# A change to a kernel

A Trainium2 kernel in raw Bass. Each change is traced through the code before it is run; then its result is given, and at the end why.

## The inputs

From the reference program:

~~~python
D_MODEL = 1024
BATCH = 1
SEQ = 512
DEPTH = 1
DEC_BATCH = 8
DEC_SEQ = 8
PAST_LEN = 1024
PAGE_SIZE = 128
HEAD_DIM = 64
N_Q_HEADS = 8
N_KV_HEADS = 2
GQA_GROUP = N_Q_HEADS // N_KV_HEADS
ATTN_WIDTH = N_Q_HEADS * HEAD_DIM
WINDOW = 128
ATTN_BLOCK = WINDOW
ROPE_THETA = 10000.0
N_GMLP_HEADS = 8
GMLP_HEAD_DIM = 64
GMLP_WIDTH = N_GMLP_HEADS * GMLP_HEAD_DIM
CHUNK = 128
MIX_WIDTH = ATTN_WIDTH + GMLP_WIDTH
Q_END = ATTN_WIDTH
K_END = Q_END + N_KV_HEADS * HEAD_DIM
V_END = K_END + N_KV_HEADS * HEAD_DIM
GU_END = V_END + GMLP_WIDTH
IN_WIDTH = GU_END + GMLP_WIDTH
N_MEM = 256
MEM_HEADS = 4
MEM_HEAD_DIM = 64
MEM_WIDTH = MEM_HEADS * MEM_HEAD_DIM
PEER_HEADS = 8
N_KEYS = 128
N_EXPERTS = N_KEYS * N_KEYS
PEER_TOPK = 16
D_KEY = 256
D_HALF = D_KEY // 2
PEER_BLOCK = 128
EPS = 1e-6
NEG_INF = -1e30
kernel_name = 'hymba_swa_sgu_peer_decode_step'
~~~

The reference program's inputs, by name, type and shape:

~~~text
x_prompt: float32 [1, 512, 1024]
x_sample: float32 [8, 8, 1024]
mem_prompt: float32 [1, 256, 1024]
cache_swa_k: float32 [1, 8, 128, 2, 64]
cache_swa_v: float32 [1, 8, 128, 2, 64]
cache_mem_k: float32 [1, 8, 256, 4, 64]
cache_mem_v: float32 [1, 8, 256, 4, 64]
g_mix: float32 [1, 1024]
w_in: float32 [1, 1024, 1792]
attn_sinks: float32 [1, 8]
g_sgu: float32 [1, 8, 64]
w_spatial: float32 [1, 8, 128, 128]
b_spatial: float32 [1, 8, 128]
g_attn_out: float32 [1, 512]
g_gmlp_out: float32 [1, 512]
w_out: float32 [1, 1024, 1024]
g_cross: float32 [1, 1024]
g_mem: float32 [1, 1024]
w_cq: float32 [1, 1024, 256]
w_mk: float32 [1, 1024, 256]
w_mv: float32 [1, 1024, 256]
w_co: float32 [1, 256, 1024]
g_ffn: float32 [1, 1024]
w_peer_q: float32 [1, 1024, 2048]
peer_sub_keys: float32 [1, 8, 2, 128, 128]
peer_u: float32 [1, 16384, 1024]
peer_v: float32 [1, 16384, 1024]
g_final: float32 [1024]
~~~

## The kernel

This version passes the check below. Parts that the changes do not touch are left out, as marked.

~~~python
from contextlib import ExitStack
import numpy as np
import concourse.bass as bass
from concourse import mybir
F32 = mybir.dt.float32
BF16 = mybir.dt.bfloat16
U32 = mybir.dt.uint32
ALU = mybir.AluOpType
ACT = mybir.ActivationFunctionType
AX_X = mybir.AxisListType.X
P = 128
D = 1024
KD = D // P
TILES = 5
NTOK = TILES * P
SAMPLES, SAMPLE_LEN = 8, 8
NS = SAMPLES * SAMPLE_LEN
PAST = 1024
HD = 64
HEADS, KV, GROUP = 8, 2, 4
NMEM = 256
MHEADS = 4
PHEADS, NKEYS, TOPK = 8, 128, 16
EPS = 1e-6
NEG = -1e30
LOWEST = -3.4028235e38
BLOCKS = 4 + 4 * PHEADS
SLOT_PHASES = ((0, (0, 1, 2, 3, 4)), (10, (0, 1, 2, 3, 4, 5)), (30, (0, 1, 2, 3, 4, 5, 7)),
               (140, (0, 1, 2, 3, 4, 5)), (270, tuple(range(9))))
WCO_BACK = 200
ROW = 2 * D
DIAGS = 6
HALF = 64
INW = 1792
CHUNKS = ((0, 512), (512, 768), (768, 1280), (1280, 1792))
ORDER = (1, 0, 2, 3, 4)
W_ORDER = [0, 4, 3, 2, 6, 1, 5, 7]
NTH = [ORDER.index(t) + 1 for t in range(TILES)]
def shape_tables():
# ... lines 40 to 44 left out
    t["eps"] = np.full((P, 1), EPS)
    t["iota"] = np.broadcast_to(np.arange(TOPK), (P, TOPK))
    seq, head, tok = r // 32, (r // 8) % 4, r % 8
    t["headsel"] = (head[:, None] == np.arange(4)[None]) * 1.0
# ... lines 49 to 71 left out
def laid_out(x):
# ... lines 73 to 87 left out
    t["gains"] = np.concatenate(cols + [bias, np.tile(bias[0:8], (16, 1))], axis=1)
# ... lines 89 to 94 left out
def hybrid_step(nc, I, O):
    ctx = ExitStack()
    with ctx:
        def sb(name, n, dt=F32):
            return ctx.enter_context(nc.sbuf_tensor(name, [P, n], dt))
        def sem(name):
            return ctx.enter_context(nc.semaphore(name))
        x_res = sb("x_res", TILES * D)
        A = sb("A", 16384)
        R = sb("R", 30272)
        ident = sb("ident", P)
        band = sb("band", 2 * P)
        eps = sb("eps", 1)
        iota = sb("iota", TOPK)
        headsel = sb("headsel", 4)
        gather = sb("gather", 2 * P)
# ... lines 111 to 116 left out
        ps = ctx.enter_context(nc.psum_tensor("ps", [P, 8 * 512], F32))
        def bank(n, w=512):
            return ps[:, n * 512:n * 512 + w]
        def v3(ap, a):
            return ap.rearrange("p (a b) -> p a b", a=a)
        def xr(t):
            return x_res[:, t * D:(t + 1) * D]
        LO, HI, ALL = slice(0, HALF), slice(HALF, P), slice(0, P)
        BOTH = v3(bank(7), 2)
        NEXT = v3(bank(6), 2)
        def quarter(n):
            return bank(7 - n // 2)[:, n % 2 * 256:(n % 2 + 1) * 256]
        def attn_rows(t):
            return LO if t == 0 else ALL
        def gate_rows(t):
            return HI if t == 0 else ALL
        def width(t):
            return NS if t == 0 else P
# ... lines 135 to 142 left out
        def w_pq(h):
            n = W_ORDER.index(h)
            return v3(A[:, n * ROW:(n + 1) * ROW], KD)
# ... lines 146 to 158 left out
        PROJ = (8192, 12288, 13952, 15616, 8192)
        def q_rows(t):
            return R[:, PROJ[t]:PROJ[t] + 512]
        def k_rows(t):
            return R[:, PROJ[t] + 512:PROJ[t] + 640]
        def v_rows_of(t):
            a = 8832 if t == 0 else 27904 + (t - 1) * P
            return R[:, a:a + P]
        def gu_rows(t):
            a = PROJ[t] + (768 if t in (0, 4) else 640)
            return R[:, a:a + 512]
        def gv_rows(t):
            a = PROJ[t] + (1280 if t in (0, 4) else 1152)
            return R[:, a:a + 512]
# ... lines 173 to 186 left out
        def M(t):
            a = 19456 + (t - 2) * D
            return v3(R[:, a:a + D], KD)
        w_cq2 = v3(R[:, 20480:22528], KD)
        def xn(t):
            a = 22528 + t % 2 * D
            return R[:, a:a + D]
# ... lines 194 to 198 left out
        def tile_T(t):
            return T0 if t == 0 else T1 if t == 1 else M(t)
        def qT_of(t):
            return qT_one if t == 1 else M(t)[:, 0:4]
        def expert_T(t):
            return T0 if t == 0 else T1 if t % 2 else M(2)
        mkT = v3(R[:, 26112:26624], 2)
        OU = R[:, 26624:27136]
# ... lines 207 to 212 left out
        def kT_of(t):
            return kT0 if t == 0 else R[:, 27392 + (t - 1) * P:27392 + t * P]
        def qcT(t):
            a = 27136 if t == 1 else 27392 + (t - 2) * 256
            return v3(R[:, a:a + 256], 2)
# ... lines 218 to 279 left out
        h_std, h_rows, h_tr, h_T = (sem(n) for n in ("h_std", "h_rows", "h_tr", "h_T"))
        n_std, n_rows, n_tr, n_T = (sem(n) for n in ("n_std", "n_rows", "n_tr", "n_T"))
        p_std, p_rows, p_tr, p_T, p_q, p_qo = (sem(n) for n in ("p_std", "p_rows", "p_tr", "p_T", "p_q", "p_qo"))
        wo_done, x1_out = sem("wo_done"), sem("x1_out")
# ... lines 284 to 294 left out
        pq_q, pq_qo, pq_t, pq_to, pq_s, pq_so = (sem(n) for n in ("pq_q", "pq_qo", "pq_t", "pq_to", "pq_s", "pq_so"))
        best_ready, gexp_ready, idx_ready = sem("best_ready"), sem("gexp_ready"), sem("idx_ready")
        landed = [sem(f"landed{i}") for i in range(len(slots))]
        gate_ready = sem("gate_ready")
        u_used, v_used = sem("u_used"), sem("v_used")
        gelu_ready, coef_ready, diag_ready, acc_added = (
            sem(n) for n in ("gelu_ready", "coef_ready", "diag_ready", "acc_added"))
        fin_std, fin_y = sem("fin_std"), sem("fin_y")
        block = ctx.enter_context(nc.Block())
        G_MIX, G_MEM, G_MRG, G_CRS = range(4)
        def chain_of(eng, s):
            state = [0]
            def count(ins):
                ins.then_inc(s, 1)
                state[0] += 1
            def hold():
                eng.wait_ge(s, state[0])
            def chain(ins):
                count(ins)
                hold()
            return chain, count, hold
        def tile_of(b):
            return (b + 4) // 8
        def tile_end(t):
            return TOPK * (8 * t + 4)
        def starts_tile(b):
            return b == 0 or b % 8 == 4
        def slot_table():
            last = {}
            for g in range(BLOCKS * TOPK):
                held = max((p for p in SLOT_PHASES if p[0] <= g), key=lambda p: p[0])[1]
                n = min(held, key=lambda i: (last.get(i, -1), held.index(i)))
                last[n] = g
                yield n
        slot_of = list(slot_table())
        def arrivals(g):
            return 16 * slot_of[:g + 1].count(slot_of[g])
        def held_by(g):
            return max((e for e in range(g) if slot_of[e] == slot_of[g]), default=None)
        PREP_AT = {1: -1, 2: 122, 3: 204, 4: 236}
        QUERY_AT = {1: 5, 2: 134, 3: 212, 4: 244}
        CROSS_AT = {1: 8, 2: 138, 3: 216, 4: 248}
        FFN_AT = {1: 28, 2: 158, 3: 237, 4: 16 * 23 + 2}
        UNIT_AT = (22, 29, 36, 43, 50, 57)
        OUT_AT = (75, 79, 83, 89, 93, 97, 103, 107, 111, 117, 121, 125)
        def query_at(s):
            return (s - 2) * TOPK + (8 if s in (4, 12) else 0)
        def query_steps(g):
            return [(s, g - query_at(s)) for s in range(BLOCKS) if 0 <= g - query_at(s) < 2 * TOPK]
        def units():
            return ((2 + u // 2, u % 2, u, at) for u, at in enumerate(UNIT_AT))
        def heads_in(r):
            return (2 * r, 2 * r + 1, 4 + 2 * r, 5 + 2 * r)
        def out_tile(n):
            return 2 + n % 3 if n < 9 else (2, 3, 4)[n - 9]
        def x1_ready(t):
            return 8 + t
        PIECES = ((LO, LO, 0, 0), (HI, HI, 1, 0), (LO, HI, 0, 1), (HI, LO, 1, 1))
        FINAL_SLOT = {18: 0, 19: 1, 21: 2, 29: 3}
        @block.sync
        def _(sp):
            def load(dst, src, s):
                sp.dma_start(dst, src).then_inc(s, 16)
            load(gains[:, :], I["gains"][:, :], ld_gains)
            for i in range(2):
                k = slice(4 * i, 4 * i + 4)
                load(mem_T[:, k], v3(I["memT"][:, :], KD)[:, k], ld_memT[i])
                load(w_mkv[:, k], v3(I["w_mkv"][:, :], KD)[:, k], ld_wmkv[i])
            def load_xT(t):
                src = I["x_sampleT"] if t == 0 else I["x_promptT"][:, (t - 1) * D:t * D]
                load(tile_T(t), v3(src, KD), ld_xT[t])
            def load_win(c):
                a, b = CHUNKS[c]
                load(w_in[c], v3(I["w_in"][:, KD * a:KD * b], KD), ld_win[c])
            def load_wpq(h):
                n = W_ORDER.index(h)
                load(w_pq(h), v3(I["w_pq"][:, n * ROW:(n + 1) * ROW], KD), ld_wpq[h % 4])
            load_xT(1)
            load_win(0)
            load(eps[:, :], I["tab_eps"][:, :], ld_tab)
            load(xr(1), I["x_prompt"][0, 0:P, :], ld_x[1])
            load(rot, v3(I["tab_rot"][:, :], TILES), ld_rot)
            for c in range(1, 4):
                load_win(c)
            load_xT(0)
            flat = I["x_sample"].rearrange("a b d -> (a b) d")
            load(xr(0)[LO], flat, ld_x[0])
            load(xr(0)[HI], flat, ld_x[0])
# ... lines 383 to 475 left out
        def _(pool):
            def small(dst, src):
                pool.dma_start(dst, src).then_inc(ld_small, 16)
# ... lines 479 to 481 left out
            pool.memset(q_bd, 0.0).then_inc(qbd_zero, 1)
            for b in range(BLOCKS):
                pool.wait_ge(idx_ready, b + 1)
                for k in range(TOPK):
                    g = b * TOPK + k
                    if held_by(g) is not None:
                        pool.wait_ge(v_used, held_by(g) + 1)
# ... lines 489 to 505 left out
        def _(act):
# ... lines 507 to 509 left out
            def mem_norm():
                act.wait_ge(ld_mem, 16)
                for j in range(2):
                    count(act.activation(junk[j], mem_x[:, j, :], ACT.Square, accum_out=ss_m[:, j:j + 1]))
                hold()
                act.activation(ss_m, ss_m, ACT.Sqrt, bias=eps[:, 0:1], scale=1.0 / D).then_inc(m_std, 1)
            def mix_norm(t):
                act.wait_ge(ld_x[t], 16 if t in (1, 2) else 32)
                chain(act.activation(junk[0], xr(t), ACT.Square, accum_out=ss_x[:, t:t + 1]))
                act.activation(ss_x[:, t:t + 1], ss_x[:, t:t + 1], ACT.Sqrt, bias=eps[:, 0:1], scale=1.0 / D)\
                   .then_inc(x_std, 1)
            def mem_out(j):
                act.wait_ge(mkv_done, j + 1)
                act.wait_ge(m_rstd, 1)
                act.activation(mk[:, j, :], bank(4 + j)[:, 0:256], ACT.Copy, scale=rs_m[:, j:j + 1]).then_inc(mkv_out, 1)
                act.activation(mv[:, j, :], bank(4 + j)[:, 256:512], ACT.Copy, scale=rs_m[:, j:j + 1]).then_inc(mkv_out, 1)
            def gates_out(t):
                act.wait_ge(pgu_done, NTH[t])
                if t == ORDER[0]:
                    act.wait_ge(mkv_done, 2)
                act.wait_ge(x_rstd, NTH[t])
                r = gate_rows(t)
                act.activation(gu_rows(t)[r], bank(2)[r], ACT.Gelu, scale=rs_x[r, t:t + 1]).then_inc(gu_out, 1)
# ... lines 533 to 541 left out
            def gating_std(t):
                act.wait_ge(gv_ssq, t + 1)
                r = gate_rows(t)
                act.activation(gv_ss[r], gv_ss[r], ACT.Sqrt, bias=eps[r, 0:1], scale=1.0 / HD).then_inc(gv_std, 1)
            def qkT_evac(t):
                act.wait_ge(qkT_done, t + 1)
                if t == 0:
                    act.activation(kT0, bank(4)[:, 256:256 + NS], ACT.Copy).then_inc(qkT_out, 1)
                    act.activation(qT_s, v3(bank(4)[:, 0:256], 4), ACT.Copy).then_inc(qkT_out, 1)
                else:
                    act.activation(kT_of(t), bank(6)[:, 0:P], ACT.Copy).then_inc(qkT_out, 1)
                    act.activation(qT_of(t), v3(bank(4), 4), ACT.Copy).then_inc(qkT_out, 1)
            def half_norm(t):
                act.wait_ge(sgu_out, t + 1)
                chain(act.activation(gv_rows(t), gu_rows(t), ACT.Square, accum_out=ss_g[:, t:t + 1]))
                act.activation(ss_g[:, t:t + 1], ss_g[:, t:t + 1], ACT.Sqrt, bias=eps[:, 0:1], scale=1.0 / 512)\
                   .then_inc(h_std, 1)
            def row_norm(t, to, done, n_ss):
                r = attn_rows(t)
                chain(act.activation(to[r], xr(t)[r], ACT.Square, accum_out=n_ss[r, t:t + 1]))
                act.activation(n_ss[r, t:t + 1], n_ss[r, t:t + 1], ACT.Sqrt, bias=eps[r, 0:1], scale=1.0 / D)\
                   .then_inc(done, 1)
# ... lines 564 to 636 left out
            act.activation(T0, v3(bank(7), KD), ACT.Copy).then_inc(f_out, 1)
            half_norm(4)
            act.wait_ge(attn_out, 2)
            chain(act.activation(pT_one.rearrange("p a b -> p (a b)")[:, 0:512], o_one, ACT.Square,
                                 accum_out=ss_a[:, 1:2]))
            act.activation(ss_a[:, 1:2], ss_a[:, 1:2], ACT.Sqrt, bias=eps[:, 0:1], scale=1.0 / 512).then_inc(n_std, 1)
            def queries_out(s):
                act.wait_ge(pq_q, s + 1)
                act.activation(q_sb, bank(4)[:, 0:256], ACT.Copy).then_inc(pq_qo, 1)
            def queriesT_out(s):
                act.wait_ge(pq_t, s + 1)
                act.activation(qT_sb, v3(bank(5)[:, 0:256], 2), ACT.Copy).then_inc(pq_to, 1)
            def scores_out(s):
                act.wait_ge(pq_s, s + 1)
                if s > 0:
                    act.wait_ge(best_ready, s)
                act.activation(ss, v3(bank(5)[:, 256:512], 2), ACT.Copy).then_inc(pq_so, 1)
            def gates(s, m):
                act.wait_ge(best_ready, s + 1)
                act.activation(gate[:, m, :], bestv, ACT.Exp, bias=negtop, accum_out=esum).then_inc(gexp_ready, 1)
            queries_out(0)
            queriesT_out(0)
            scores_out(0)
            act.wait_ge(gvn_out, TILES)
            act.activation(mv_l, mv, ACT.Copy).then_inc(mv_moved, 1)
            gates(0, 0)
            def prep(t, step):
                if step == 0:
                    act.wait_ge(*((x1_out, 2) if t == 1 else (o_add, x1_ready(t))))
                    if t == 2:
                        act.wait_ge(u_used, 4 * TOPK)
                    if t > 2:
                        act.wait_ge(l_pv, t)
                    to = xn(1) if t == 1 else xn(0) if t == 2 else U_s.rearrange("p a b -> p (a b)")
                    row_norm(t, to, p_std, ss_c)
                elif step == 3:
                    act.wait_ge(p_q, t + 1)
                    act.activation(qcT(t), v3(bank(0 if t == 2 else 2)[:, 0:256], 2), ACT.Copy).then_inc(p_qo, 1)
            act.wait_ge(sgu_out, TILES)
            prep(1, 0)
            queries_out(1)
            queriesT_out(1)
            scores_out(1)
            def ffn(t, part):
                if part == 0:
                    act.wait_ge(l_add, 2 * t)
                    if t >= 2:
                        act.wait_ge(u_used, tile_end(t - 2))
                    row_norm(t, xn(t), f_std, ss_f)
                elif part in (5, 8):
                    h = (part - 5) // 3
                    act.wait_ge(f_tr, 2 * t + h)
                    act.activation(expert_T(t)[:, 4 * h:4 * h + 4, :], v3(bank(6), 4), ACT.Copy).then_inc(f_out, 1)
            def cross(t, step):
                if step == 4:
                    act.wait_ge(l_max, t + 1)
                    for i in range(MHEADS):
                        src = (BOTH if i < 2 else NEXT)[:, i % 2, :]
                        ins = act.activation(U_s[:, i, :], src, ACT.Exp, bias=nmx[:, i:i + 1], scale=0.125,
                                             accum_out=rs[:, i:i + 1])
                    ins.then_inc(l_exp, 1)
                elif step == 8:
                    act.wait_ge(l_pT, t + 1)
                    act.activation(U_p[:, 0:4, :], v3(bank(7), 4), ACT.Copy).then_inc(l_pTo, 1)
                    act.activation(U_p[:, 4:8, :], v3(bank(6), 4), ACT.Copy)\
                       .then_inc(l_pTo, 1)
                elif step == 15:
                    act.wait_ge(l_oT, t + 1)
                    act.activation(oT_l, BOTH[:, :, 0:P], ACT.Copy).then_inc(l_oTo, 1)
            def unit(t, r, u, step):
                if step == 4:
                    act.wait_ge(a_max, u + 1)
                    for i in range(4):
                        act.activation(U_s[:, i, :], U_s[:, i, :], ACT.Exp, bias=nmx[:, 4 + i:5 + i],
                                       accum_out=rs[:, 4 + i:5 + i])
                    act.activation(es[:, 4:8], es[:, 4:8], ACT.Exp).then_inc(a_exp, 1)
                elif step == 8:
                    act.wait_ge(a_pT, u + 1)
                    act.wait_ge(*((a_pv, u) if u > 0 else (l_pv, 2)))
                    act.activation(U_p[:, 0:4, :], v3(bank(7), 4), ACT.Copy).then_inc(a_pTo, 1)
                    act.activation(U_p[:, 4:8, :], v3(bank(6), 4), ACT.Copy)\
                       .then_inc(a_pTo, 1)
                elif step == 13 and r == 1:
                    act.wait_ge(a_o, 2 * (t - 1))
                    chain(act.activation(U_p[:, 0:4, :], v3(OU, 4), ACT.Square, accum_out=ss_a[:, t:t + 1]))
                    act.activation(ss_a[:, t:t + 1], ss_a[:, t:t + 1], ACT.Sqrt, bias=eps[:, 0:1], scale=1.0 / 512)\
                       .then_inc(n_std, 1)
            def diagonal(b, k):
                g = b * TOPK + k
                col = slice(k, k + 1)
                act.wait_ge(u_used, g + 1)
                act.activation(hgelu[:, b % 2, col], hdot[:, b % 2, col], ACT.Gelu).then_inc(gelu_ready, 1)
                if k == 0:
                    act.wait_ge(gate_ready, b + 1)
                act.wait_ge(gelu_ready, g + 1)
                act.activation(coef[:, b % 2, col], gate[:, b % 4, col], ACT.Copy, scale=hgelu[:, b % 2, col])\
                   .then_inc(coef_ready, 1)
                if g >= DIAGS:
                    act.wait_ge(v_used, g - DIAGS + 1)
                act.wait_ge(coef_ready, g + 1)
                act.activation(diag[:, g % DIAGS, :], fold[:, 0:HALF], ACT.Copy, scale=coef[:, b % 2, col])\
                   .then_inc(diag_ready, 1)
            def final(t):
                act.wait_ge(acc_added, t + 1)
                spare = expert_T(1 if t == 3 else 2)
                chain(act.activation(spare, v3(xr(t), KD), ACT.Square, accum_out=stat[:, 64 + t:65 + t]))
                act.activation(stat[:, 64 + t:65 + t], stat[:, 64 + t:65 + t], ACT.Sqrt, bias=eps[:, 0:1],
                               scale=1.0 / D).then_inc(fin_std, 1)
            act.wait_ge(ld_ffn, 32)
            for b in range(BLOCKS):
                for k in range(TOPK):
                    g = b * TOPK + k
                    for n, step in query_steps(g):
                        if step == 9 and n > 1:
                            queries_out(n)
                        if step == 11 and n > 1:
                            queriesT_out(n)
                        if step == 13 and n > 1:
                            scores_out(n)
                        if step == 21:
                            gates(n, n % 4)
                    if k == 9 and b in FINAL_SLOT:
                        final(FINAL_SLOT[b])
                    diagonal(b, k)
                    for t, at in CROSS_AT.items():
                        cross(t, g - at)
                    for t, r, u, at in units():
                        unit(t, r, u, g - at)
                    for t in PREP_AT:
                        if g == PREP_AT[t]:
                            prep(t, 0)
                        if g == QUERY_AT[t] + 2 + (t > 1):
                            prep(t, 3)
                    for t, at in FFN_AT.items():
                        ffn(t, g - at)
            final(TILES - 1)
        @block.vector
        def _(dve):
            chain, _, _ = chain_of(dve, chain_v)
            def gains_of(g, a, b, w):
                return gains[:, g * KD + a:g * KD + b].unsqueeze(2).broadcast_to([P, b - a, w])
            def sample_sinks():
                dve.wait_ge(ld_small, 32)
                dve.wait_ge(ld_late, 80)
                for kv in range(KV):
                    ins = dve.tensor_tensor(tmp[:, kv * 4:kv * 4 + 4], sinks[:, kv * 4:kv * 4 + 4], headsel[:, :],
                                            ALU.mult)
                chain(ins)
                chain(dve.tensor_reduce(sinks_s[:, :], v3(tmp[:, 0:8], 2), AX_X, ALU.add))
            def mask_gating():
                dve.wait_ge(ld_gating, 16 * 19)
                dve.wait_ge(x_std, 3)
                dve.tensor_tensor(wsp, wsp, triu.unsqueeze(1).broadcast_to([P, HEADS, P]), ALU.mult)
                for h in range(HEADS):
                    ins = dve.tensor_tensor(w_smp[:, h, :].rearrange("p (b r) -> p b r", b=16),
                                            blocks.rearrange("p (b r) -> p b r", b=16),
                                            w8[:, h, :].unsqueeze(1).broadcast_to([P, 16, 8]), ALU.mult)
                ins.then_inc(w_masked, 1)
            def gained(x, g, w):
                return dve.tensor_tensor(x, x, gains_of(g, 0, KD, w), ALU.mult)
# ... lines 797 to 806 left out
                def ang(a, b, heads):
                    return rot[rows, t, a:b].unsqueeze(1).broadcast_to([nr, heads, b - a])
# ... lines 809 to 822 left out
            def mix_gain(t):
                dve.wait_ge(ld_xT[t], 16 if t < 3 else 32)
                gained(tile_T(t), G_MIX, width(t)).then_inc(xg_ready, 1)
            def mix_scale(t):
                dve.wait_ge(x_std, NTH[t])
                dve.reciprocal(rs_x[:, t:t + 1], ss_x[:, t:t + 1]).then_inc(x_rstd, 1)
                dve.wait_ge(x_rstd, NTH[t])
                chain(dve.tensor_scalar(rot[:, t, :], rot[:, t, :], rs_x[:, t:t + 1], None, ALU.mult))
            def queries_out(t):
                dve.wait_ge(pq_done, NTH[t])
                if t == TILES - 1:
                    dve.wait_ge(p_rows, 1)
                rope(bank(0), q_rows(t), t, HEADS).then_inc(q_out, 1)
                dve.wait_ge(q_out, NTH[t])
# ... lines 837 to 845 left out
            def gating_squares(t):
                r = gate_rows(t)
                gv = gv_rows(t)[r].rearrange("p (h d) -> p h d", d=HD)
                dve.wait_ge(gv_out, NTH[t])
                chain(dve.tensor_tensor(t3[r], gv, gv, ALU.mult))
                dve.tensor_reduce(gv_ss[r], t3[r], AX_X, ALU.add).then_inc(gv_ssq, 1)
                dve.wait_ge(gv_ssq, t + 1)
# ... lines 853 to 870 left out
            def half_rows(t):
                dve.wait_ge(h_std, t)
                chain(dve.reciprocal(rs_g[:, t:t + 1], ss_g[:, t:t + 1]))
                dve.tensor_scalar(gu_rows(t), gu_rows(t), rs_g[:, t:t + 1], None, ALU.mult).then_inc(h_rows, 1)
            def half_take(t):
                dve.wait_ge(h_tr, t)
                q = 3 if t == TILES - 1 else 5
                dve.tensor_tensor(tile_T(t)[:, 4:8], v3(bank(q), 4), gains_of(G_MRG, 4, 8, P), ALU.mult).then_inc(h_T, 1)
            def scale_rows(dst, src, rows, n_rs, n_ss, std, n, done):
                dve.wait_ge(std, n)
                chain(dve.reciprocal(n_rs[rows], n_ss[rows]))
                return dve.tensor_scalar(dst[rows], src[rows], n_rs[rows], None, ALU.mult).then_inc(done, 1)
# ... lines 883 to 885 left out
            dve.wait_ge(mkv_done, 2)
            queries_out(1)
            mix_gain(0)
            keys_out(1)
# ... lines 890 to 893 left out
            mix_scale(2)
            queries_out(0)
            keys_out(0)
            sample_sinks()
            mask_gating()
            gating_squares(0)
            queries_out(2)
            dve.wait_ge(qkT_out, 2)
            for bg in range(2):
# ... lines 903 to 934 left out
            gating_squares(2)
            queries_out(3)
            mix_gain(4)
            dve.wait_ge(pv_done, 1)
# ... lines 939 to 956 left out
            dve.tensor_tensor(T0[:, 4:8], v3(bank(5), KD)[:, 4:8], gains_of(G_MRG, 4, 8, NS), ALU.mult).then_inc(p_T, 1)
            queries_out(4)
            gated(2)
            half_rows(2)
            def add_halves(done, out):
                dve.wait_ge(done, 1)
                for c, rows in enumerate((LO, HI)):
                    to = xr(0)[LO, c * 512:(c + 1) * 512]
                    ins = dve.tensor_tensor(to, to, bank(7)[rows], ALU.add)
                ins.then_inc(out, 1)
# ... lines 967 to 1007 left out
            def ffn(t):
                dve.wait_ge(f_std, t + 1)
                r = attn_rows(t)
                chain(dve.reciprocal(rs_f[r, t:t + 1], ss_f[r, t:t + 1]))
                for to in (LO, HI) if t == 0 else (ALL,):
                    ins = dve.scalar_tensor_tensor(xn(t)[to], xr(t)[r], rs_f[r, t:t + 1], g_ffn[r], ALU.mult, ALU.mult)
                ins.then_inc(xn_ready, 1)
# ... lines 1015 to 1024 left out
            def attn_scaled(t, rows):
                dve.wait_ge(n_std, t)
                chain(dve.reciprocal(rs_a[:, t:t + 1], ss_a[:, t:t + 1]))
                dve.tensor_scalar(rows, rows, rs_a[:, t:t + 1], None, ALU.mult).then_inc(n_rows, 1)
            def attn_take(t):
                dve.wait_ge(n_tr, t)
                dve.tensor_tensor(tile_T(t)[:, 0:4], v3(bank(1 if t == 1 else 6), 4), gains_of(G_MRG, 0, 4, P),
                                  ALU.mult).then_inc(n_T, 1)
            dve.wait_ge(attn_out, 2)
            attn_scaled(1, o_one)
            half_take(4)
            attn_take(1)
            def top16(values, vals, inds):
                chain(dve.max(vals[:, 0:8], values))
                chain(dve.max_index(inds[:, 0:8], vals[:, 0:8], values))
                chain(dve.match_replace(values, vals[:, 0:8], values, LOWEST))
                chain(dve.max(vals[:, 8:16], values))
                return dve.max_index(inds[:, 8:16], vals[:, 8:16], values)
            def top_keys(s, c):
                if c == 0:
                    dve.wait_ge(pq_so, s + 1)
                chain(top16(ss[:, c, :], topv[:, c, :], topi[:, c, :]))
            def best_pairs(s):
                if s > 0:
                    dve.wait_ge(gexp_ready, s)
                    dve.wait_ge(idx_ready, s)
                c3 = cand.rearrange("p (a b) -> p a b", a=TOPK)
                chain(dve.tensor_tensor(c3, topv[:, 0, :].unsqueeze(2).broadcast_to([P, TOPK, TOPK]),
                                        topv[:, 1, :].unsqueeze(1).broadcast_to([P, TOPK, TOPK]), ALU.add))
                chain(top16(cand, bestv, besti))
                dve.tensor_scalar(negtop, bestv[:, 0:1], -1.0, None, ALU.mult).then_inc(best_ready, 1)
            def experts_of(s, m):
                dve.tensor_scalar(parts[:, 0, :], besti, 4, None, ALU.logical_shift_right)
                chain(dve.tensor_scalar(parts[:, 1, :], besti, 15, None, ALU.bitwise_and))
                hot = onehot.rearrange("p (a b) -> p a b", b=TOPK)
                chain(dve.tensor_tensor(hot, parts.rearrange("p c k -> p (c k)").unsqueeze(2)
                                        .broadcast_to([P, 2 * TOPK, TOPK]),
                                        iota[:, :].unsqueeze(1).broadcast_to([P, 2 * TOPK, TOPK]), ALU.is_equal))
                hot4 = onehot.rearrange("p (c a b) -> p c a b", c=2, b=TOPK)
                for c in range(2):
                    ins = dve.tensor_tensor(hot4[:, c], hot4[:, c],
                                            topi[:, c, :].unsqueeze(1).broadcast_to([P, TOPK, TOPK]), ALU.mult)
                chain(ins)
                chain(dve.tensor_reduce(chosen.rearrange("p c k -> p (c k)"), hot, AX_X, ALU.add))
                if s >= 4:
                    last = (s - 4) * TOPK + TOPK - 1
                    dve.wait_ge(landed[slot_of[last]], arrivals(last))
                dve.scalar_tensor_tensor(idx[:, m, :], chosen[:, 0, :], float(NKEYS), chosen[:, 1, :],
                                         ALU.mult, ALU.add).then_inc(idx_ready, 1)
            def finish_gates(s, m):
                dve.wait_ge(gexp_ready, s + 1)
                chain(dve.reciprocal(rsum, esum))
                dve.tensor_scalar(gate[:, m, :], gate[:, m, :], rsum, None, ALU.mult).then_inc(gate_ready, 1)
            for c in range(2):
                top_keys(0, c)
            dve.wait_ge(mv_moved, 1)
            dve.wait_ge(mem_stored, 16 * 4)
            best_pairs(0)
            experts_of(0, 0)
            finish_gates(0, 0)
            dve.wait_ge(wo_done, 3)
            dve.tensor_tensor(xr(1), xr(1), ps[:, 1024:2048], ALU.add).then_inc(x1_out, 1)
            def prep_rows(t):
                if t == 1:
                    dve.wait_ge(x1_out, 2)
                xs = xn(1) if t == 1 else xn(0) if t == 2 else U_s.rearrange("p a b -> p (a b)")
                scale_rows(xs, xr(t), ALL, rs_c[:, t:t + 1], ss_c[:, t:t + 1], p_std, t + 2, p_rows)
            def prep_take(t):
                dve.wait_ge(p_tr, t + 2)
                dst = T1 if t == 1 else M(2) if t == 2 else U_p
                src = ps[:, 0:1024] if t == 2 else ps[:, 1024:2048]
                dve.tensor_tensor(dst, v3(src, KD), gains_of(G_CRS, 0, KD, P), ALU.mult).then_inc(p_T, 1)
# ... lines 1097 to 1118 left out
            def unit(t, r, u, step):
# ... lines 1120 to 1141 left out
                elif step == 12:
                    dve.wait_ge(a_pv, u + 1)
                    if t > 2 and r == 0:
                        dve.wait_ge(n_tr, t - 1)
                    if u == 0:
                        dve.wait_ge(l_wo, 2)
                    for i in range(2):
                        ins = dve.tensor_tensor(OU[:, hs[2 * i] * HD:(hs[2 * i] + 2) * HD].rearrange("p (h d) -> p h d", d=HD),
                                                v3(bank(7)[:, i * P:(i + 1) * P], 2),
                                                rden[:, 4 + 2 * i:6 + 2 * i].unsqueeze(2).broadcast_to([P, 2, HD]), ALU.mult)
                    ins.then_inc(a_o, 1)
                elif step == 15 and r == 1:
                    attn_scaled(t, OU)
                elif step == 20 and r == 1:
                    attn_take(t)
            def out_add(n):
                t, q = out_tile(n), n // 3
                dve.wait_ge(o_mm, n + 1)
                part = xr(t)[:, q * 256:(q + 1) * 256]
                dve.tensor_tensor(part, part, bank(7 - n % 2)[:, 0:256], ALU.add).then_inc(o_add, 1)
            def add_acc(t):
                dve.wait_ge(v_used, tile_end(t))
                for n, (tokens, rows, q, c) in enumerate(PIECES):
                    to = xr(t)[LO if t == 0 else tokens, c * 512:(c + 1) * 512]
                    ins = dve.tensor_tensor(to, to, bank(2 * (t % 2) + q)[rows], ALU.add)
                    if t == 0 and n in (0, 2):
                        chain(ins)
                ins.then_inc(acc_added, 1)
            def final(t):
                dve.wait_ge(ld_ffn, 48)
                dve.wait_ge(fin_std, t + 1)
                c = stat[:, 72 + t:73 + t]
                chain(dve.reciprocal(c, stat[:, 64 + t:65 + t]))
                dve.scalar_tensor_tensor(xr(t), xr(t), c, g_fin, ALU.mult, ALU.mult).then_inc(fin_y, 1)
            for b in range(BLOCKS):
                t = tile_of(b)
                if starts_tile(b):
                    dve.wait_ge(xn_ready, t + 1)
                for k in range(TOPK):
                    g = b * TOPK + k
                    dve.wait_ge(landed[slot_of[g]], arrivals(g))
                    if g >= 2 * TOPK:
                        dve.wait_ge(gelu_ready, g - 2 * TOPK + 1)
                    u = u_rows[slot_of[g]]
                    dve.tensor_tensor_reduce(u, u, xn(t), 1.0, 0.0, ALU.mult, ALU.add, hdot[:, b % 2, k:k + 1]).then_inc(u_used, 1)
                    for n, step in query_steps(g):
                        if n == 1 and step in (16, 17):
                            top_keys(1, step - 16)
                        if n > 1 and step in (14, 15):
                            top_keys(n, step - 14)
                        if step == 18:
                            best_pairs(n)
                        if step == 20:
                            experts_of(n, n % 4)
                        if step == 23:
                            finish_gates(n, n % 4)
                    if k == 3 and b > 0 and starts_tile(b):
                        add_acc(t - 1)
                    if k == 12 and b in FINAL_SLOT:
                        final(FINAL_SLOT[b])
                    for t2, at in CROSS_AT.items():
                        cross(t2, g - at)
                    for t2, r, n, at in units():
                        unit(t2, r, n, g - at)
                    for n, at in enumerate(OUT_AT):
                        if g == at + 3:
                            out_add(n)
                    for t2, at in PREP_AT.items():
                        if g == at + (2 if t2 > 1 else 1):
                            prep_rows(t2)
                        if g == at + (6 if t2 > 1 else 5):
                            prep_take(t2)
                    for t2, at in FFN_AT.items():
                        if g == at + 2:
                            ffn(t2)
            add_acc(TILES - 1)
            final(TILES - 1)
        @block.tensor
        def _(pe):
            def product(out, lhs, rhs, n=KD):
                for k in range(n):
                    ins = pe.matmul(out, lhs(k), rhs(k), start=(k == 0), stop=(k == n - 1))
                return ins
            for j in range(2):
                for k in range(KD):
                    if j == 0 and k % 4 == 0:
                        pe.wait_ge(ld_wmkv[k // 4], 16)
                        pe.wait_ge(mg_ready, k // 4 + 1)
# ... lines 1230 to 1296 left out
            def sample_probs_T():
                pe.wait_ge(sc_exp, 1)
                for j in range(4):
                    pe.transpose(bank(7)[:, j * P:(j + 1) * P], s_smp[:, j, 0:P], ident[:, :])
                    ins = pe.transpose(bank(5)[0:NS, j * P:(j + 1) * P], s_smp[:, j, P:P + NS], ident[:, :])
                ins.then_inc(pT_done, 1)
# ... lines 1303 to 1316 left out
            def sample_rows():
                pe.wait_ge(so_exp, 1)
                for kv in range(KV):
                    for bg in range(2):
                        ins = pe.matmul(bank(7)[LO, kv * 256:(kv + 1) * 256], v3(gather[:, :], 2)[:, bg, 0:NS],
                                        o_exp[:, kv * 2 + bg, :], start=(bg == 0), stop=(bg == 1))
                ins.then_inc(so_done, 1)
            def sample_T(rows, done, split):
                for k in range(KD):
                    r, q = (HI, 5) if split and k >= 4 else (LO, 7)
                    ins = pe.transpose(bank(q)[:, k * NS:(k + 1) * NS], rows[r, k * P:(k + 1) * P], ident[r, r])
                ins.then_inc(done, 1)
            def halves_beside(lhs, rhs, n):
                for k in range(n):
                    for c, rows in enumerate((LO, HI)):
                        ins = pe.matmul(bank(7)[rows], lhs(k), rhs(k, c), start=(k == 0), stop=(k == n - 1))
                return ins
# ... lines 1334 to 1464 left out
            def heads_of(s):
                return (s, s + 4) if s < 4 else ((s + 4) % 8,)
            def q_mm(s, first=0, end=None):
                t = tile_of(s)
                if first == 0:
                    pe.wait_ge(f_out, 2 * t + 1)
                    if s > 0:
                        pe.wait_ge(pq_qo, s)
                    if s < 4:
                        pe.wait_ge(ld_wpq[s], 32)
                steps = [(j, h, k) for k in range(KD) for j, h in enumerate(heads_of(s))]
                for j, h, k in steps[first:end]:
                    rows = ALL if t > 0 else (LO, HI)[j]
                    ins = pe.matmul(bank(4)[rows, 0:256], expert_T(t)[:, k, :], w_pq(h)[:, k, :],
                                    start=(k == 0), stop=(k == KD - 1))
                if end is None or end == len(steps):
                    ins.then_inc(pq_q, 1)
            def q_T(s):
                pe.wait_ge(pq_qo, s + 1)
                if s > 0:
                    pe.wait_ge(pq_so, s)
                for j in range(2):
                    ins = pe.transpose(bank(5)[:, j * P:(j + 1) * P], q_sb[:, j * P:(j + 1) * P], ident[:, :])
                ins.then_inc(pq_t, 1)
            def scores(s):
                pe.wait_ge(pq_to, s + 1)
                if s > 0:
                    pe.wait_ge(pq_so, s)
                hs = heads_of(s)
                for j, h in enumerate(hs):
                    r = slice(0, P) if len(hs) == 1 else slice(j * NS, (j + 1) * NS)
                    for c in range(2):
                        ins = pe.matmul(bank(5)[r, 256 + c * P:256 + (c + 1) * P], qT_sb[:, c, r],
                                        skT[:, (2 * h + c) * P:(2 * h + c + 1) * P], start=True, stop=True)
                ins.then_inc(pq_s, 1)
            def attn_T(t, rows, out):
                pe.wait_ge(n_rows, t)
                for k in range(4):
                    ins = pe.transpose(out[:, k * P:(k + 1) * P], rows[:, k * P:(k + 1) * P], ident[:, :])
                ins.then_inc(n_tr, 1)
            q_mm(0)
            half_T(4)
            pe.wait_ge(h_T, 3)
            q_T(0)
            attn_T(1, o_one, bank(1))
            pe.wait_ge(sgu_out, TILES)
            pe.wait_ge(ld_sk, 16)
            scores(0)
            pe.wait_ge(n_T, 1)
            pe.wait_ge(h_T, 4)
            for c in range(2):
                product(bank(2 + c), lambda k: T1[:, k, :], lambda k: w_out[:, 2 * c:2 * c + 2, k, :]).then_inc(wo_done, 1)
            q_mm(1)
            q_T(1)
            scores(1)
            def prep(t, step):
                if step == 0:
                    pe.wait_ge(p_rows, t + 2)
                    if t == 1:
                        pe.wait_ge(x1_out, 2)
                    elif t == 2:
                        pe.wait_ge(acc_added, 1)
                    else:
                        pe.wait_ge(p_qo, t - 1)
                        pe.wait_ge(acc_added, 2)
                    xs = xn(1) if t == 1 else xn(0) if t == 2 else U_s.rearrange("p a b -> p (a b)")
                    for k in range(KD):
                        a = (0 if t == 2 else 1024) + k * P
                        ins = pe.transpose(ps[:, a:a + P], xs[:, k * P:(k + 1) * P], ident[:, :])
                    ins.then_inc(p_tr, 1)
                else:
                    c = step - 1
                    if c == 0:
                        pe.wait_ge(p_T, t + 2)
                        if t == 2:
                            pe.wait_ge(ld_wcq, 32)
                    w = w_cq if t == 1 else w_cq2
                    xT = T1 if t == 1 else M(2) if t == 2 else U_p
                    out = bank(0 if t == 2 else 2)[:, c * P:(c + 1) * P]
                    ins = product(out, lambda k: w[:, k, c * P:(c + 1) * P], lambda k: xT[:, k, :])
                    if c == 1:
                        ins.then_inc(p_q, 1)
            def ffn(t, part):
                if part in (3, 6):
                    h = (part - 3) // 3
                    pe.wait_ge(xn_ready, t + 1)
                    pe.wait_ge(l_add, 2 * t)
                    if t == 1 and h == 0:
                        pe.wait_ge(a_pTo, 2)
                    if h == 1:
                        pe.wait_ge(f_out, 2 * t)
                    for k in range(4):
                        ins = pe.transpose(bank(6)[:, k * P:(k + 1) * P], xn(t)[:, (4 * h + k) * P:(4 * h + k + 1) * P],
                                           ident[:, :])
                    ins.then_inc(f_tr, 1)
# ... lines 1560 to 1598 left out
            def unit(t, r, u, step):
                keys = slice(27392 + (t - 2) * P, 27392 + t * P)
                if step == 0:
                    if u == 0:
                        pe.wait_ge(p_qo, 1)
                        pe.wait_ge(qkT_out, 2 * TILES)
                    else:
                        pe.wait_ge(a_sc, u)
                    for j in range(2):
                        for rows, q in ((LO, 2), (HI, 3)):
                            ins = pe.matmul(bank(q)[:, j * 256:(j + 1) * 256], qT_of(t)[rows, 2 * r + j, :], R[rows, keys], start=True, stop=True)
                    ins.then_inc(a_qk, 1)
                elif step == 6:
                    pe.wait_ge(a_exp, u + 1)
                    if u == 0:
                        pe.wait_ge(l_add, 2)
                    else:
                        pe.wait_ge(a_o, u)
                    if u == 1:
                        pe.wait_ge(f_out, 3)
                    if r == 1:
                        pe.wait_ge(n_T, t - 1)
                    for i in range(8):
                        ins = pe.transpose(quarter(i // 2)[:, i % 2 * P:(i % 2 + 1) * P],
                                           U_s[:, i // 2, (i % 2) * P:(i % 2 + 1) * P], ident[:, :])
                    ins.then_inc(a_pT, 1)
                elif step == 9:
                    pe.wait_ge(a_pTo, 2 * u + 2)
                    for i in range(4):
                        for c in range(2):
                            ins = pe.matmul(bank(7)[:, i * HD:(i + 1) * HD], U_p[:, 2 * i + c, :],
                                            v_rows_of(t - 1 + c)[:, (i // 2) * HD:(i // 2 + 1) * HD], start=(c == 0),
                                            stop=(c == 1))
                    ins.then_inc(a_pv, 1)
                elif step == 17 and r == 1:
                    pe.wait_ge(a_pTo, 2 * min(u + 2, 6))
                    attn_T(t, OU, bank(6))
            def out_piece(n):
                t, q = out_tile(n), n // 3
                pe.wait_ge(ld_wout, 32 + 16 * (q + 1))
                pe.wait_ge(n_T, t)
                if n >= 2:
                    pe.wait_ge(o_add, n - 1)
                product(bank(7 - n % 2)[:, 0:256], lambda k: M(t)[:, k, :], lambda k: w_piece[:, k, :]).then_inc(o_mm, 1)
            def expert(b, k):
                g, t = b * TOPK + k, tile_of(b)
                first, last = starts_tile(b) and k == 0, g + 1 == tile_end(t)
                if first and t >= 2:
                    pe.wait_ge(acc_added, t - 1)
                if first and t == 1:
                    pe.wait_ge(a_sc, 6)
                if first and t == 2:
                    pe.wait_ge(p_qo, 2)
                if first and t == 3:
                    pe.wait_ge(p_qo, 4)
                pe.wait_ge(diag_ready, g + 1)
                for tokens, rows, q, c in PIECES:
                    ins = pe.matmul(bank(2 * (t % 2) + q)[rows], diag[tokens, g % DIAGS, :],
                                    v_rows[slot_of[g]][tokens, c * 512:(c + 1) * 512], start=first, stop=last)
                ins.then_inc(v_used, 1)
            pe.wait_ge(attn_out, 2)
            for b in range(BLOCKS):
                for k in range(TOPK):
                    g = b * TOPK + k
                    for t, r, u, at in units():
                        if g > at:
                            unit(t, r, u, g - at)
                    for t, r, u, at in units():
                        if g == at:
                            unit(t, r, u, 0)
                    for n, at in enumerate(OUT_AT):
                        if g == at:
                            out_piece(n)
                    for t in PREP_AT:
                        if g == PREP_AT[t] + (3 if t > 1 else 2):
                            prep(t, 0)
                        for c in range(2):
                            if g == QUERY_AT[t] + c:
                                prep(t, 1 + c)
                    for t, at in CROSS_AT.items():
                        cross(t, g - at)
                    for t, at in FFN_AT.items():
                        ffn(t, g - at)
                    expert(b, k)
                    for n, step in query_steps(g):
                        if n > 1 and step < KD:
                            w = len(heads_of(n))
                            q_mm(n, w * step, w * step + w)
                        if n > 1 and step == 9:
                            q_T(n)
                        if n > 1 and step == 11:
                            scores(n)
_INS = ['x_prompt', 'x_sample', 'mem_prompt', 'cache_swa_k', 'cache_swa_v', 'cache_mem_v', 'attn_sinks', 'g_sgu',
        'w_co', 'g_ffn', 'g_final']
_OUTS = {"y_p": (1, 512, D), "y_s": (8, 8, D), "swa_k_p": (1, 1, P, KV, HD), "swa_v_p": (1, 1, P, KV, HD),
         "mem_k": (1, 1, NMEM, MHEADS, HD), "mem_v": (1, 1, NMEM, MHEADS, HD),
         "swa_k_s": (1, 8, P, KV, HD), "swa_v_s": (1, 8, P, KV, HD), "sgu_v": (1, 8, 8, HEADS, HD)}
def kernel(**inputs):
    import concourse.bacc as _bacc
    from concourse.bass_utils import run_bass_kernel_spmd as _run
    nc = _bacc.Bacc("TRN2", target_bir_lowering=False, num_devices=1)
    arrays, I, O = {}, {}, {}
    for name in _INS:
        a = np.ascontiguousarray(inputs[name])
        arrays[f"in_{name}"] = a
        I[name] = nc.dram_tensor(f"in_{name}", a.shape, F32, kind="ExternalInput").ap()
    for name, a in laid_out({k: np.asarray(v) for k, v in inputs.items()}).items():
        arrays[f"in_{name}"] = a
        I[name] = nc.dram_tensor(f"in_{name}", a.shape, F32, kind="ExternalInput").ap()
    for name, a in shape_tables().items():
        arrays[f"tab_{name}"] = a
        I["tab_" + name] = nc.dram_tensor(f"tab_{name}", a.shape, F32, kind="ExternalInput").ap()
    for name, shape in _OUTS.items():
        O[name] = nc.dram_tensor(f"out_{name}", shape, F32, kind="ExternalOutput").ap()
    hybrid_step(nc, I, O)
    r = _run(nc, [arrays], core_ids=[0])
    return tuple(r.results[0][f"out_{name}"] for name in _OUTS)
~~~

## The check

Each version is built for the chip and then run in the instruction-level simulator with its race detector on. The run must end, and the outputs must be finite and agree with the reference within bounds. A version can fail by a data race, a semaphore race, a deadlock, NaN or inf, wrong values, a read of memory that it has not written, or a refusal by the build. The simulator fills memory that was never written with NaN and refuses most reads of bytes that still belong to an earlier tile.

## Change 1, to the kernel above

~~~diff
--- before.py
+++ after.py
@@ -331,16 +331,16 @@
             return 16 * slot_of[:g + 1].count(slot_of[g])
         def held_by(g):
             return max((e for e in range(g) if slot_of[e] == slot_of[g]), default=None)
-        PREP_AT = {1: -1, 2: 122, 3: 204, 4: 236}
-        QUERY_AT = {1: 5, 2: 134, 3: 212, 4: 244}
-        CROSS_AT = {1: 8, 2: 138, 3: 216, 4: 248}
-        FFN_AT = {1: 28, 2: 158, 3: 237, 4: 16 * 23 + 2}
-        UNIT_AT = (22, 29, 36, 43, 50, 57)
+        PREP_AT = {1: 0, 2: 122, 3: 204, 4: 236}
+        QUERY_AT = {1: 6, 2: 134, 3: 212, 4: 244}
+        CROSS_AT = {1: 9, 2: 138, 3: 216, 4: 248}
+        FFN_AT = {1: 29, 2: 158, 3: 237, 4: 16 * 23 + 2}
+        UNIT_AT = (21, 30, 37, 44, 51, 58)
         OUT_AT = (75, 79, 83, 89, 93, 97, 103, 107, 111, 117, 121, 125)
         def query_at(s):
-            return (s - 2) * TOPK + (8 if s in (4, 12) else 0)
+            return (s - 2) * TOPK + (8 if s in (2, 3, 4, 12) else 0)
         def query_steps(g):
-            return [(s, g - query_at(s)) for s in range(BLOCKS) if 0 <= g - query_at(s) < 2 * TOPK]
+            return [(s, g - query_at(s)) for s in range(2, BLOCKS) if 0 <= g - query_at(s) < 2 * TOPK]
         def units():
             return ((2 + u // 2, u % 2, u, at) for u, at in enumerate(UNIT_AT))
         def heads_in(r):
@@ -673,10 +673,6 @@
                     act.wait_ge(p_q, t + 1)
                     act.activation(qcT(t), v3(bank(0 if t == 2 else 2)[:, 0:256], 2), ACT.Copy).then_inc(p_qo, 1)
             act.wait_ge(sgu_out, TILES)
-            prep(1, 0)
-            queries_out(1)
-            queriesT_out(1)
-            scores_out(1)
             def ffn(t, part):
                 if part == 0:
                     act.wait_ge(l_add, 2 * t)
@@ -746,12 +742,20 @@
             for b in range(BLOCKS):
                 for k in range(TOPK):
                     g = b * TOPK + k
+                    if g == 3:
+                        queries_out(1)
+                    if g == 5:
+                        queriesT_out(1)
+                    if g == 7:
+                        scores_out(1)
+                    if g == 13:
+                        gates(1, 1)
                     for n, step in query_steps(g):
-                        if step == 9 and n > 1:
+                        if step == 9:
                             queries_out(n)
-                        if step == 11 and n > 1:
+                        if step == 11:
                             queriesT_out(n)
-                        if step == 13 and n > 1:
+                        if step == 13:
                             scores_out(n)
                         if step == 21:
                             gates(n, n % 4)
@@ -1184,10 +1188,16 @@
                         dve.wait_ge(gelu_ready, g - 2 * TOPK + 1)
                     u = u_rows[slot_of[g]]
                     dve.tensor_tensor_reduce(u, u, xn(t), 1.0, 0.0, ALU.mult, ALU.add, hdot[:, b % 2, k:k + 1]).then_inc(u_used, 1)
+                    if g in (8, 9):
+                        top_keys(1, g - 8)
+                    if g == 10:
+                        best_pairs(1)
+                    if g == 11:
+                        experts_of(1, 1)
+                    if g == 14:
+                        finish_gates(1, 1)
                     for n, step in query_steps(g):
-                        if n == 1 and step in (16, 17):
-                            top_keys(1, step - 16)
-                        if n > 1 and step in (14, 15):
+                        if step in (14, 15):
                             top_keys(n, step - 14)
                         if step == 18:
                             best_pairs(n)
@@ -1514,9 +1524,6 @@
             pe.wait_ge(h_T, 4)
             for c in range(2):
                 product(bank(2 + c), lambda k: T1[:, k, :], lambda k: w_out[:, 2 * c:2 * c + 2, k, :]).then_inc(wo_done, 1)
-            q_mm(1)
-            q_T(1)
-            scores(1)
             def prep(t, step):
                 if step == 0:
                     pe.wait_ge(p_rows, t + 2)
@@ -1636,7 +1643,7 @@
             def out_piece(n):
                 t, q = out_tile(n), n // 3
                 pe.wait_ge(ld_wout, 32 + 16 * (q + 1))
-                pe.wait_ge(n_T, t)
+                pe.wait_ge(n_T, TILES - 1 if n == 1 else t)
                 if n >= 2:
                     pe.wait_ge(o_add, n - 1)
                 product(bank(7 - n % 2)[:, 0:256], lambda k: M(t)[:, k, :], lambda k: w_piece[:, k, :]).then_inc(o_mm, 1)
@@ -1680,13 +1687,19 @@
                     for t, at in FFN_AT.items():
                         ffn(t, g - at)
                     expert(b, k)
+                    if g in (0, 1):
+                        q_mm(1, 8 * g, 8 * g + 8)
+                    if g == 3:
+                        q_T(1)
+                    if g == 5:
+                        scores(1)
                     for n, step in query_steps(g):
-                        if n > 1 and step < KD:
+                        if step < KD:
                             w = len(heads_of(n))
                             q_mm(n, w * step, w * step + w)
-                        if n > 1 and step == 9:
+                        if step == 9:
                             q_T(n)
-                        if n > 1 and step == 11:
+                        if step == 11:
                             scores(n)
 _INS = ['x_prompt', 'x_sample', 'mem_prompt', 'cache_swa_k', 'cache_swa_v', 'cache_mem_v', 'attn_sinks', 'g_sgu',
         'w_co', 'g_ffn', 'g_final']
~~~

### Trace

1. Hunks in order.
 - Schedule: tile 1 prep `-1→0`, query `5→6`, cross `8→9`, ffn `28→29`. Unit 0 goes `22→21`; units 1 to 5 go up by one. `query_at` becomes 8 and 24 for s = 2, 3. `query_steps` starts at s = 2.
 - ScalarE before the loop: `prep(1,0)` and the three evacuations of s = 1 go.
 - ScalarE loop: those evacuations at g = 3, 5, 7, and `gates(1, 1)` at g = 13 (q_sb, qT_sb, ss, gate, banks 4 and 5).
 - VectorE loop: s = 1 work at g = 8, 9, 10, 11, 14.
 - TensorE before the loop: `q_mm(1)`, `q_T(1)`, `scores(1)` go.
 - `out_piece(1)` waits for `n_T` 4, not 3.
 - TensorE loop: q_mm(1) halves at g = 0, 1, q_T at 3, scores at 5.

2. Is any stage of s = 1 lost, or a count short? Formerly s = 1 had `query_at` -16, so the loop did its steps 16, 17, 18, 20, 21, 23 at g = 0, 1, 2, 4, 5, 7. All six have replacements: top keys 8 and 9, pairs 10, experts 11, gates 13, finish 14. `heads_of(1)` is (1, 5), so `steps` has 16 entries. The calls cover 0..8 and 8..16, and the second has `end == len(steps)`, so `pq_q` reaches 2 once.

3. Can s = 1 lock the engines together?
 - TensorE g = 0 waits for `f_out` 1, `pq_qo` 1 and `ld_wpq[1]` 32, all met by work ahead of the loop.
 - ScalarE g = 3 waits for `pq_q` 2 from TensorE g = 1. TensorE's expert(3) needs diag_ready 4, issued after that evacuation, and q_T(1) follows expert(3).
 - ScalarE g = 5 waits for `pq_t` 2, from TensorE g = 3. Scores follow expert(5); ScalarE g = 7 needs `pq_s` 2.
 - VectorE g = 8 waits for `pq_so` 2 from ScalarE g = 7, which needs u_used only through diagonal 6.
 Every edge points to an earlier trip.

4. Are gates and indices ready when their blocks start? The pool needs `idx_ready` 2 for g = 16; it comes at g = 11. ScalarE needs `gate_ready` 2 at g = 16: finish is at 14, after gates at 13, after best_ready 2 at 10.
 For s = 2 (start 8): q_mm 8..15, evacuations 17, 19, 21, top keys 22 and 23, pairs 26, experts 28, gates 29, finish 31; block 2 starts at 32.
 For s = 3 (start 24): q_mm 24..31, pairs 42, experts 44, gates 45, finish 47; block 3 starts at 48. s = 4 still starts at 40, with top keys at 54. Each finish is ordered before its block's first use by semaphore.

5. Are the shared query buffers safe?
 - Bank 4: q_mm(2) at g = 8 waits for `pq_qo` 2 (ScalarE g = 3).
 - Bank 5: q_T and scores both wait for `pq_so` s.
 - `ss`: scores_out(2) waits for `best_ready` 2, after both top_keys(1).
 - `bestv`, `negtop`: best_pairs(2) at 26 waits for `gexp_ready` 2 (g = 13) and `idx_ready` 2.
 - `esum`: gates(1) waits for best_ready 2. VectorE issues that after finish_gates(0), whose read of esum was chained.
 - `topi`: top_keys(2) at 22 follows experts_of(1) at 11, whose readers are chained. These close.

6. T0 is now read by q_mm(3) to g = 31, formerly to 23. Does a printed line overwrite it in that time? `expert_T(1)` is T1, and `final` uses T1 or M(2). T0's address and the first-use waits of the gather slots (lines 489 to 505) are left out. In print nothing touches T0 there; an alias with the slot that joins at g = 30 cannot be tested.

7. Prep of tile 1. ScalarE g = 0 norms into xn(1) after `x1_out` 2, and block 0 reads xn(0), another region. VectorE g = 1 waits for `p_std` 3. TensorE g = 2 waits for `p_rows` 3 and x1_out 2, then transposes into banks 2 and 3, whose earlier reader was the add that raised x1_out. VectorE take is at g = 5, TensorE projects at 6 and 7, and ScalarE evacuates at 8 (`p_qo`). Cross starts at 9, and unit 0 waits for `p_qo` 1 before writing banks 2 and 3. The dependencies keep their direction.

8. Unit 0 moves two trips closer to cross 1 (offset 14 becomes 12).
 - U_s: cross transposes U_s for `l_pT`, which ScalarE takes at cross step 8 (g = 17), so that TensorE read precedes g = 21 in its queue. The Trainium skill's TensorE page says matmuls start and complete in program order, so a_qk also covers those reads. VectorE's first unit steps are left out.
 - U_p: ScalarE step 8 at g = 29 waits for `l_pv` 2.
 - Banks 6 and 7: TensorE step 6 at g = 27 waits for `l_add` 2.

9. Can that last wait deadlock? TensorE runs units before cross in a trip, so at g = 27 only cross steps through 17 have been issued. ScalarE's oT copy is at step 15 (g = 24), leaving TensorE steps 16 and 17 for the output product. Were part of that product at step 18 or 19, the wait would never end. TensorE's `cross` is left out, so this is not decided in print. If VectorE adds at g = 28 or 29 it can still get there: with six slots, gathers 28 and 29 need v_used 23 and 24, already given.

10. Unit 1 against ffn 1. Unit 1 step 6 is at g = 36 and waits for `f_out` 3 and `a_o` 1. ScalarE raises f_out to 3 at g = 37, needing TensorE's second transpose group at g = 35. Diagonal 37 needs v_used 32. VectorE gives a_o 1 at g = 33, needing a_pv 1 from g = 30. TensorE waits, then goes on. ffn's first transposes at g = 32 wait for `a_pTo` 2 (ScalarE g = 29), so bank 6 has been emptied. q_mm(4) at 40 waits for f_out 3.

11. Units' far end. Unit 5 at 58: attn_T(4) at g = 75 into bank 6, and VectorE's attn_take at g = 78. That take now follows the g = 78 dot product, so u_used 79 no longer covers it for out_piece(1) at g = 79, which writes bank 6. The changed wait, `n_T` 4, covers it: four takes, tiles 1 to 4, the last needing only n_tr from g = 75. out_piece(0) writes bank 7, last read at VectorE g = 70; `n_rows` 4 from g = 73 precedes it at TensorE's step 17 in the same trip. Tile 1's first expert at g = 64 waits for `a_sc` 6, so banks 2 and 3 are free.

12. No printed fault. The riskiest new access is out_piece(1) into bank 6, closed by `pe.wait_ge(n_T, TILES - 1 if n == 1 else t)`. What remains is a deadlock at unit 0's `l_add` wait, should the unprinted cross steps reach past 17, and slot waits out of sight. The forecast is a pass.

Verdict before the run: it passes the check (chance of passing: 77 in 100).

### Result

The version passed the check. It also gave the right result on a Trainium2 chip.

## Why change 1 passed

A near version failed with a data race:

~~~text
PsumBankConflict: PSUM bank conflict (core 0): DVE READ(ps) and the earlier PE WRITE(ps) both use PSUM bank 6, partitions 0-31, and nothing orders them: the earlier instruction is PE instruction #1102 and engine DVE is only synchronized with PE instructions through #1085.
Prior Instruction I-12959 :  PE Matmult out=[dt.float32@ps_set+3072:[[4096, 128], [1, 256]]] in=[dt.float32@R_set+18432:[[30272, 128], [1, 256]], dt.float32@R_set+20992:[[30272, 128], [1, 128]]] start_tensor_calc=False stop_tensor_calc=False tile_size=(128, 128) tile_position=(0, 0) 
[cut]
~~~

From that version to this one:

~~~diff
--- before.py
+++ after.py
@@ -1644,5 +1644,5 @@
                 t, q = out_tile(n), n // 3
                 pe.wait_ge(ld_wout, 32 + 16 * (q + 1))
-                pe.wait_ge(n_T, t)
+                pe.wait_ge(n_T, TILES - 1 if n == 1 else t)
                 if n >= 2:
                     pe.wait_ge(o_add, n - 1)
~~~

The tight place is bank 6 near g = 78. `attn_T(t, OU, bank(6))` fills it for tile 4 at g = 75 (58 + 17). VectorE's `attn_take(t)` reads it at g = 78 (58 + 20), and `out_piece(1)` writes `bank(7 - n % 2)`, bank 6 again, at g = 79.

In the kernel before the change, unit 5 started at 57, so the take stood at g = 77, ahead of the dot product for g = 78. TensorE's expert(78) waits for `diag_ready` 79, which needs `u_used` 79, so that chain covered the take. Moved to g = 78, the take follows that dot product and is no longer covered.

For n = 1, t is 3, so `pe.wait_ge(n_T, t)` asks for three takes; tile 4's is the fourth. `pe.wait_ge(n_T, TILES - 1 if n == 1 else t)` asks for four.

The near version differs only there. Its message names a PE write at ps+3072, which is bank 6, with an operand at R+20992, which is `M(3)` (20480) plus 512, so k = 4 of tile 3. Of the pieces written to bank 6, 1 and 7 take tile 3, and only the wait of `out_piece(1)` differs between the versions. The DVE reader is not named beyond its bank; the fourth count of `n_T`, which the repair adds to the wait, is raised by `attn_take(4)` alone. The deciding rule is the message's: two engines using one bank with nothing ordering them.

The trace in hindsight. The forecast was right. Step 11 decided it: it found that the take follows the g = 78 dot product, so `u_used` 79 stops covering it, and that four takes close the gap. The near version's run bears this out. One sentence is false as written: step 3's "Every edge points to an earlier trip". `q_T(1)` at g = 3 needs `pq_qo` 2 from ScalarE's g = 3, and `scores(1)` at g = 5 needs `pq_to` 2 from ScalarE's g = 5, both in the same trip. Those evacuations need only TensorE work of earlier trips, so there is still no cycle. Steps 6, 8 and 9 rested partly on left-out lines. The pass settles the doubts of step 9 (no endless wait on `l_add` 2) and step 6 (no T0 clash reported) in the simulator; the separate chip run gave the right result.

To carry over. When a schedule table moves an evacuation by one trip, recount whether it still precedes the instruction whose semaphore had covered it by queue order; here the next writer of the PSUM bank needed a wait counting that last evacuation.
